# A change to a kernel

A Trainium2 kernel in raw Bass. Each change is traced through the code before it is run; then its result is given, and at the end why.

## The inputs

From the reference program:

~~~python
D_MODEL = 1024
BATCH = 1
SEQ = 512
DEPTH = 2
N_EVEN = (DEPTH + 1) // 2
N_ODD = DEPTH // 2
NORM_EPS = 1e-6
SSD_HEAD_DIM = 64
SSD_HEADS = 16
SSD_GROUPS = 2
SSD_HEADS_PER_GROUP = SSD_HEADS // SSD_GROUPS
SSD_STATE = 128
SSD_CHUNK = 128
CONV_WIDTH = 4
D_SSM = SSD_HEADS * SSD_HEAD_DIM
CONV_DIM = D_SSM + 2 * SSD_GROUPS * SSD_STATE
GLA_HEADS = 4
GLA_KEY_DIM = D_MODEL // 2
GLA_VAL_DIM = D_MODEL
GLA_HEAD_K = GLA_KEY_DIM // GLA_HEADS
GLA_HEAD_V = GLA_VAL_DIM // GLA_HEADS
GLA_GATE_RANK = 16
GLA_GATE_NORM = 16.0
GLA_CHUNK = 64
IN_SIZES = (D_SSM, CONV_DIM, SSD_HEADS, GLA_KEY_DIM, GLA_KEY_DIM, GLA_VAL_DIM, GLA_VAL_DIM, GLA_GATE_RANK)
IN_COLS = sum(IN_SIZES)
MIX_WIDTH = D_SSM + GLA_VAL_DIM
MLA_HEADS = 16
MLA_NOPE = 64
MLA_ROPE = 32
MLA_V = 64
MLA_Q_RANK = 384
MLA_KV_RANK = 256
ROPE_THETA = 10000.0
ATTN_BLOCK = 128
FFN_HIDDEN = -(-(8 * D_MODEL) // (3 * 256)) * 256
CHUNK = 64
N_MIXERS = 2
RET_HEADS = 4
RET_QK_DIM = 256
RET_V_DIM = 512
EPS = 1e-6
def setup_inputs(seed=0):
    out = dict(first_inputs(seed))
    for name, value in second_inputs(seed + 1).items():
        if name != "x":
            out[name + "_2"] = value
    return out
def setup_inputs(seed=0):
    import zlib
    import numpy as np
    out = dict(_drawn_inputs(seed))
    spreads = {}
    factors = {'ssd_norm': 3.488,
     'gla_norm': 5.521,
     'mix_norm_odd': 8.0,
     'q_lora_norm': 8.0,
     'kv_lora_norm': 8.0,
     'q_nope_norm': 8.0,
     'q_rope_norm': 8.0,
     'k_nope_norm': 8.0,
     'k_rope_norm': 8.0,
     'mix_norm_2': 3.027,
     'ffn_norm_2': 4.25,
     'ret_out_norm_2': 6.954,
     'sb_q_norm_2': 108.08,
     'sb_k_norm_2': 105.608}
    for name, (base, spread) in spreads.items():
        noise = np.random.default_rng([zlib.crc32(name.encode()), seed]).standard_normal(out[name].shape)
        drawn = base * np.exp(spread * noise) if base else spread * noise
        out[name] = jnp.asarray(drawn.astype(out[name].dtype))
    for name, factor in factors.items():
        out[name] = (out[name] * factor).astype(out[name].dtype)
    return out
~~~

## The kernel

This version passes the check below. Parts that the changes do not touch are left out, as marked.

~~~python
import itertools
from contextlib import ExitStack
import concourse.bass as bass
from concourse import mybir
ALU = mybir.AluOpType
ACT = mybir.ActivationFunctionType
F32 = mybir.dt.float32
F32R = mybir.dt.float32r
I32 = mybir.dt.int32
AX_X = mybir.AxisListType.X
P = 128
T = 512
TB = T // P
D = 1024
KD = D // P
# ... lines 16 to 18 left out
HALF = HID // P // 2
# ... lines 20 to 84 left out
def weight_chunks(i, layers):
    import numpy as np
    out = []
    def add(a):
        k, n = a.shape[0] // P, a.shape[1]
        out.append(a.reshape(k, P, n).transpose(1, 0, 2).reshape(P, k * n))
    def residual(w):
        for t in range(4):
            add(w[:, 256 * t:256 * t + 256])
# ... lines 94 to 160 left out
STAGE_WIDTHS = {"ssd": [384] + [2048] * 14, "gla": [2048] * 16, "mla": [2048, 1280, 2048] + [1088] * 8 + [2048] * 4,
                "ret": [2048] * 32, "sb": [2048, 1024] * 8 + [2048] * 4}
FFN_WIDTHS = ([2048] * HALF + [HALF * P] * KD) * 2
# ... lines 164 to 174 left out
STAGE_CHUNKS = {"ssd": 11 + 4, "gla": 12 + 4, "mla": 11 + 4, "ret": 32, "sb": 20,
                "ffn0": 38, "ffn1": 38, "ffn2": 38, "ffn3": 38}
def vector_params(i):
    import numpy as np
    def tiles(v):
# ... lines 180 to 185 left out
    p["norm_l1"] = tiles(i["mix_norm_even"][0])
    p["norm_ffn0"] = tiles(i["ffn_norm"][0])
    p["norm_mla"] = tiles(i["mix_norm_odd"][0])
    p["norm_ffn1"] = tiles(i["ffn_norm"][1])
    p["norm_ret"] = tiles(i["mix_norm_2"][0])
    p["norm_ffn2"] = tiles(i["ffn_norm_2"][0])
    p["norm_sb"] = tiles(i["mix_norm_2"][1])
    p["norm_ffn3"] = tiles(i["ffn_norm_2"][1])
    p["conv_w"] = i["conv_w"][0].reshape(4, 12, P).transpose(2, 1, 0).reshape(P, 48)
    p["conv_b"] = tiles(i["conv_b"][0])
    p["dt_bias"] = pad(i["dt_bias"][0])
    p["a_log"] = pad(i["a_log"][0])
    p["d_skip"] = tiles(np.repeat(i["d_skip"][0], 64))
    p["ssd_norm"] = tiles(i["ssd_norm"][0])
    p["gk_b"] = tiles(i["gla_gk_b"][0])
    p["gla_norm"] = tiles(i["gla_norm"][0])
    p["q_lora"] = tiles(i["q_lora_norm"][0])
    p["kv_lora"] = tiles(i["kv_lora_norm"][0])
# ... lines 204 to 206 left out
    p["ret_norm"] = tiles(i["ret_out_norm_2"][0].reshape(-1))
# ... lines 208 to 213 left out
def build_program(nc, x_in, weights, general_in, param_in, phase_in, out, general_at, param_at, phase_at, layers):
    n_chunks = weights.shape[0]
    first_chunk, n = {}, 0
    for name in layers:
        first_chunk[name] = n
        n += STAGE_CHUNKS[name]
    with ExitStack() as stack:
        def sb(name, shape, dt=F32):
# ... lines 222 to 224 left out
        x = sb("x", [P, KD, T])
        h_hi = sb("h_hi", [P, KD, T], F32R)
        h_lo = sb("h_lo", [P, KD, T], F32R)
        a_hi = sb("a_hi", [P, HALF, T], F32R)
        a_lo = sb("a_lo", [P, HALF, T], F32R)
        raw = sb("raw", [P, 2, CHUNK])
        w_hi = sb("w_hi", [P, 2, CHUNK], F32R)
        w_lo = sb("w_lo", [P, 2, CHUNK], F32R)
        gen = sb("gen", [P, general_in.shape[1]])
        par = sb("par", [P, param_in.shape[1]])
        scratch_len = (nc.sbuf_bytes_remaining() if callable(nc.sbuf_bytes_remaining) else nc.sbuf_bytes_remaining) // 4 - 72
        scr = sb("scr", [P, scratch_len])
        ps = stack.enter_context(nc.psum_tensor("ps", [P, 8, T], F32))
# ... lines 238 to 260 left out
        s_split = sem("chunk_split")
        s_used = sem("chunk_used")
# ... lines 263 to 269 left out
        s_res = sem("x_tile_updated")
# ... lines 271 to 273 left out
        s_mix = sem("mixer_output_ready")
        s_out = sem("output_stored")
        norm_of, res_before, mix_before, ffn_before = {}, {}, {}, {}
        n_norm = n_res = n_mix = n_ffn = 0
        for name in layers:
            res_before[name], mix_before[name], ffn_before[name] = n_res, n_mix, n_ffn
# ... lines 280 to 283 left out
            n_mix += {"ssd": 8, "gla": 8, "mla": 8, "ret": 16, "sb": 8}.get(name, 0)
            n_ffn += 2 if name.startswith("ffn") else 0
        phase_order = [name for name in layers if name in phase_at]
        gain_of = {"ssd": "norm_l1", "gla": "norm_l1", "ffn0": "norm_ffn0", "mla": "norm_mla", "ffn1": "norm_ffn1",
                   "ret": "norm_ret", "ffn2": "norm_ffn2", "sb": "norm_sb", "ffn3": "norm_ffn3"}
        def has_norm(name):
            return name != "gla" or "ssd" not in layers
        def late_rstd(name):
            return name.startswith("ffn") or name == "sb"
        def norm_bank(name):
# ... lines 294 to 299 stand in the diff
        def product(pe, out_ap, terms, ready=None):
            n = 3 * len(terms)
            i = 0
            for t, (lh, ll, rh, rl) in enumerate(terms):
                if ready and t in ready:
                    pe.wait_ge(*ready[t])
                for a, b in ((lh, rh), (lh, rl), (ll, rh)):
                    mm = pe.matmul(out_ap, a, b, start=(i == 0), stop=(i == n - 1))
                    i += 1
            return mm
        def weight(slot, kb, ncols, k, c0, n, base=0):
            s = slice(base + k * ncols + c0, base + k * ncols + c0 + n)
            return w_hi[:, slot, s], w_lo[:, slot, s]
        def features(pe, out_ap, slot, ncols, c0, n, kb=KD, base=0, hi=h_hi, lo=h_lo, k0=0,
# ... lines 314 to 321 stand in the diff
                    for i, (a, b) in enumerate(((wh, hi[:, k, :]), (wh, lo[:, k, :]), (wl, hi[:, k, :]))):
                        mm = pe.matmul(ps[:, bank, :], a, b, start=(k == 0 and i == 0), stop=(k == KD - 1 and i == 2))
            return mm
        def tokens(pe, out_ap, slot, ncols, c0, n, tb):
            s = slice(tb * P, (tb + 1) * P)
            terms = []
            for k in range(KD):
                wh, wl = weight(slot, KD, ncols, k, c0, n)
                terms.append((h_hi[:, k, s], h_lo[:, k, s], wh, wl))
# ... lines 331 to 429 left out
        m_pt = take(4 * T, kb=4)
# ... lines 431 to 461 left out
        RW = [T - kb * P for kb in range(TB)]
        RO = [sum(RW[:kb]) for kb in range(TB)]
# ... lines 464 to 471 left out
        SBW = [T - kb * P for kb in range(TB)]
# ... lines 473 to 479 left out
        k_v = take(T)
        k_l = take(2 * SBN, e=2)
        k_o = take(T)
        k_gain = take(1)
        k_z = [ps[:, 3 * e:3 * e + 3, :].rearrange("p b n -> p (b n)") for e in range(2)]
        k_hi, k_lo = [a[:, 8:11, :].rearrange("p k n -> p (k n)") for a in (a_hi, a_lo)]
# ... lines 486 to 489 left out
        s_kvc, s_kvt, s_kv = sem("sb_v_copied"), sem("sb_v_turned"), sem("sb_v_tokens")
        s_kz, s_kl, s_ksp, s_klt, s_kw = (sem("sb_z"), sem("sb_log"), sem("sb_softplus_split"), sem("sb_log_weight"),
                                          sem("sb_weight"))
        s_ko, s_kod = sem("sb_o"), sem("sb_pair_done")
        block = stack.enter_context(nc.Block())
        @block.sync
        def _(sp):
            sp.dma_start(x[:, :, :], x_in).then_inc(s_x, 16)
            for at, n_pairs, pair in chunk_runs(layers):
                with sp.Fori(at, at + n_pairs) as i:
                    for slot, width in enumerate(pair):
                        sp.wait_ge(s_split, 2 * i + slot + 1)
                        sp.dma_start(raw[:, slot, 0:width],
                                     weights[bass.ds(2 * i + slot, 1), :, 0:width].rearrange("a p n -> p (a n)"))\
                          .then_inc(s_raw[slot], 16)
            sp.wait_ge(s_res, 8 * n_res + 2)
# ... lines 506 to 510 left out
        def _(pool):
            pool.sem_inc(s_split, 2)
            for at, n_pairs, pair in chunk_runs(layers):
                with pool.Fori(at, at + n_pairs) as i:
                    for slot, width in enumerate(pair):
                        pool.wait_ge(s_raw[slot], 16 * i + 16)
                        pool.wait_ge(s_used, 2 * i + slot + 1)
                        pool.sem_inc(s_begun, 1)
                        for piece in pieces(width):
                            ins = pool.tensor_copy(w_hi[:, slot, piece], raw[:, slot, piece])
                        ins.then_inc(s_hi, 1)
                        pool.wait_ge(s_hi, 2 * i + slot + 1)
                        for piece in pieces(width):
                            ins = pool.tensor_tensor(w_lo[:, slot, piece], raw[:, slot, piece],
                                                     w_hi[:, slot, piece].bitcast(F32), ALU.subtract)
                        ins.then_inc(s_split, 1)
        @block.tensor
        def _(pe):
            pe.sem_inc(s_used, 2)
            pe.wait_ge(s_gen, 32)
            def norm(name):
                n, bank = norm_of[name], norm_bank(name)
                pe.wait_ge(s_acc, n + 1)
                pe.matmul(ps[:, bank, :], ones, norm_sq[:, 0, :], start=True, stop=False)
                for k in (KD - 2, KD - 1):
                    pe.wait_ge(s_sq, 8 * n + k + 1)
                    mm = pe.matmul(ps[:, bank, :], ones, norm_sq[:, k, :], start=False, stop=(k == KD - 1))
                mm.then_inc(s_mean, 1)
            def chunk_split(c):
                pe.wait_ge(s_split, c + 3)
            def h_ready(name):
                return {k: (s_h, 8 * norm_of[name] + k + 1) for k in range(KD)}
            def ffn(name):
                n = ffn_before[name]
                for half in range(2):
                    c0 = first_chunk[name] + 19 * half
                    u0 = HALF * (n + half)
                    def hidden(m, b, slot, ready=None):
                        chunk_split(c0 + m)
                        pe.wait_ge(s_ffn, u0 + m + 1)
                        if ready:
                            features2(pe, (b, 2 + b), slot, ready).then_inc(s_used, 1)
                            return
                        features(pe, ps[:, b, :], slot, 256, 0, P)
                        features(pe, ps[:, 2 + b, :], slot, 256, P, P).then_inc(s_used, 1)
# ... lines 556 to 558 left out
                    with pe.Fori(0, HALF // 2) as i:
                        for j in range(2):
                            hidden(2 * i + 1 + j, (1 + j) % 2, (c0 + 1 + j) % 2)
                    pe.wait_ge(s_ffn, u0 + HALF + 1)
                    ready = {HALF - 1: (s_ffn, u0 + HALF + 2)}
                    c1 = c0 + HALF
                    r0 = 8 * (res_before[name] + half)
                    with pe.Fori(0, KD // 2) as i:
                        for j in range(2):
# ... lines 568 to 580 stand in the diff
                for r in range(2):
                    chunk_split(c0 + 1 + r)
                    features(pe, ps[:, 1 + 2 * r, :], (c0 + 1 + r) % 2, 256, 0, P)
                    features(pe, ps[:, 2 + 2 * r, :], (c0 + 1 + r) % 2, 256, P, P).then_inc(s_used, 1)
                pe.wait_ge(s_cum, 1)
                for w, src in enumerate((d_dt, d_cum)):
                    for tb in range(TB):
                        mm = pe.transpose(ps[:, 5, (w * TB + tb) * 16:(w * TB + tb) * 16 + 16],
# ... lines 589 to 608 left out
                def proj(u, j, half):
                    if half == 0:
                        chunk_split(c0 + 3 + u)
# ... lines 612 to 630 left out
                def mix(u, j):
                    ahead = j < 3
# ... lines 633 to 640 left out
                    if ahead:
# ... lines 642 to 649 left out
                    if ahead:
                        proj(u + 1, j + 1, 1).then_inc(s_used, 1)
                    y_head(u, 0)
                    if ahead:
                        sum_spread(2 * u + 2)
                    y_head(u, 1)
                with pe.Fori(0, 2) as g:
                    pe.wait_ge(s_bcur, g + 1)
                    proj(4 * g, 0, 0)
                    proj(4 * g, 0, 1).then_inc(s_used, 1)
                    for j in range(4):
                        mix(4 * g + j, j)
# ... lines 662 to 666 left out
            def gla(c0):
# ... lines 668 to 673 left out
                def slot(hd, r):
                    return (c0 + 3 * hd + r) % 2
                def proj_qk(hd):
                    chunk_split(c0 + 3 * hd)
                    pe.wait_ge(s_gqk, hd + 1)
                    features(pe, ps[:, 0, :], slot(hd, 0), 256, 0, P)
                    features(pe, ps[:, 1, :], slot(hd, 0), 256, P, P).then_inc(s_used, 1)
                def proj_v(hd, tb):
                    if tb == 0:
                        chunk_split(c0 + 3 * hd + 1)
                        pe.wait_ge(s_gv, hd + 1)
                    return tokens(pe, ps[:, 2 + tb // 2, (tb % 2) * 256:(tb % 2) * 256 + 256], slot(hd, 1), 256, 0, 256, tb)
                def proj_g(hd):
                    chunk_split(c0 + 3 * hd + 2)
                    pe.wait_ge(s_ggs, hd + 1)
                    features(pe, ps[:, 4, :], slot(hd, 2), 256, 0, P)
                    features(pe, ps[:, 5, :], slot(hd, 2), 256, P, P).then_inc(s_used, 1)
                def mix(hd, ahead):
# ... lines 692 to 702 left out
                    if ahead:
# ... lines 704 to 719 left out
                    if ahead:
                        mm.then_inc(s_used, 1)
# ... lines 722 to 743 left out
                mm.then_inc(s_used, 1)
# ... lines 745 to 747 left out
            def mla(c0):
                chunk_split(c0)
                features2(pe, (0, 1), c0 % 2, h_ready("mla")).then_inc(s_used, 1)
                chunk_split(c0 + 1)
                features(pe, ps[:, 2, :], (c0 + 1) % 2, 160, 0, P)
                features(pe, ps[0:32, 3, :], (c0 + 1) % 2, 160, P, 32).then_inc(s_used, 1)
                chunk_split(c0 + 2)
                features(pe, ps[:, 4, :], c0 % 2, 256, 0, P)
                features(pe, ps[:, 5, :], c0 % 2, 256, P, P).then_inc(s_used, 1)
                pe.wait_ge(s_mpre, 1)
                for k in range(5):
                    bank = 6 if k < 3 else 7
# ... lines 760 to 763 left out
                def proj_q(u, j, e, ready=None):
                    if e == 0:
                        chunk_split(c0 + 3 + u)
                    features(pe, ps[b96, e, :], (c0 + 3 + j) % 2, 192, 96 * e, 96, kb=3,
                             ready=ready)
# ... lines 769 to 774 left out
                def proj_v(u, j):
# ... lines 776 to 780 left out
                    mm.then_inc(s_used, 1)
# ... lines 782 to 815 left out
                def pair(u, j, ahead, further):
                    for s in range(8):
# ... lines 818 to 826 left out
                        if ahead and s == 2:
# ... lines 828 to 830 left out
                        if ahead and s == 4:
                            means(u + 1)
                    weighted(u, 1)
                    if ahead:
# ... lines 835 to 855 left out
                with pe.Fori(0, 3) as i:
# ... lines 857 to 860 left out
            def ret(c0, half):
                pe.wait_ge(s_res, 8 * (res_before["ret"] + half) + 2)
                def head(j):
                    hd = 2 * half + j
                    c = c0 + 6 * j
                    slot = [(c0 + r) % 2 for r in range(6)]
                    chunk_split(c)
                    pe.wait_ge(s_rg, 2 * hd + 1)
                    features2(pe, (0, 1), slot[0], h_ready("ret")).then_inc(s_used, 1)
                    chunk_split(c + 1)
                    features(pe, ps[:, 2, :], slot[1], 256, 0, P)
                    pe.wait_ge(s_rr, hd + 1)
                    features(pe, ps[:, 3, :], slot[1], 256, P, P).then_inc(s_used, 1)
                    pe.wait_ge(s_rp, 4 * hd + 1)
                    pe.wait_ge(s_rsq, 4 * hd + 1)
                    for r in range(2):
                        chunk_split(c + 2 + r)
                        for tb in range(TB):
                            mm = tokens(pe, ps[:, 4 + 2 * r + tb // 2, (tb % 2) * 256:(tb % 2) * 256 + 256],
                                        slot[2 + r], 256, 0, 256, tb)
                        mm.then_inc(s_used, 1)
                    for r in range(2):
                        chunk_split(c + 4 + r)
                        pe.wait_ge(s_rq, 2 * hd + r + 1)
                        features(pe, ps[:, 2 * r, :], slot[4 + r], 256, 0, P)
                        features(pe, ps[:, 2 * r + 1, :], slot[4 + r], 256, P, P).then_inc(s_used, 1)
                    pe.wait_ge(s_rv, 2 * hd + 2)
                    for kb in range(TB):
                        if kb > 1:
                            pe.wait_ge(s_rp, 4 * hd + kb)
                        for k in range(2):
                            mm = pe.matmul(ps[:, 4 + kb % 2, 0:RW[kb]], r_k[:, k, kb * P:(kb + 1) * P],
                                           r_q[:, k, kb * P:T], start=(k == 0), stop=(k == 1))
# ... lines 894 to 899 left out
                    for v in range(4):
                        if v > 1:
                            pe.wait_ge(s_rsq, 4 * hd + v)
                        for kb in range(TB):
                            mm = pe.matmul(ps[:, 6 + v % 2, kb * P:T], r_v[:, kb, v * P:(v + 1) * P],
                                           r_p[:, RO[kb]:RO[kb] + RW[kb]], start=(kb == 0), stop=(kb == TB - 1),
# ... lines 906 to 910 left out
                with pe.Fori(0, 2) as j:
                    head(j)
            def stick(c0):
                halves = [slice(64 * e, 64 * e + 64) for e in range(2)]
                kb_order = (0, 1, 3, 2)
                def proj_q(w):
                    chunk_split(c0 + 2 * w)
                    pe.wait_ge(s_kv, w)
                    features(pe, ps[:, 6, :], c0 % 2, 256, 0, P).then_inc(s_kpq, 1)
                def proj_k(w):
                    pe.wait_ge(s_kod, w)
                    features(pe, ps[:, 7, :], c0 % 2, 256, P, P).then_inc(s_used, 1)
# ... lines 923 to 926 left out
                def proj_v(w, part):
                    if part == 0:
                        chunk_split(c0 + 2 * w + 1)
                        pe.wait_ge(s_kln, w + 1)
                    for k in range(4 * part, 4 * part + 4):
                        wh, wl = weight((c0 + 1) % 2, KD, P, k, 0, P)
                        for i, (a, b) in enumerate(((wh, h_hi[:, k, :]), (wh, h_lo[:, k, :]), (wl, h_hi[:, k, :]))):
                            mm = pe.matmul(ps[:, 6, :], a, b, start=(k == 0 and i == 0), stop=(k == KD - 1 and i == 2))
                    if part == 1:
                        mm.then_inc(s_used, 1)
# ... lines 937 to 942 left out
                def scores(u):
                    pe.wait_ge(s_kqn, u + 1)
                    for kb in kb_order:
                        for e, r in enumerate(halves):
                            if kb == 0:
                                pe.wait_ge(s_kw, 2 * u + e + 1)
                            pe.matmul(k_z[e][:, SBO[kb]:SBO[kb] + SBW[kb]], k_k[r, kb * P:(kb + 1) * P],
                                      k_q[r, kb * P:T], start=(kb != 3), stop=False, skip_group_check=True)
                    for e in range(2):
                        for kb in kb_order:
                            mm = pe.matmul(k_z[e][:, SBO[kb]:SBO[kb] + P], k_ident, k_mask, start=False, stop=True,
                                           skip_group_check=True)
                        mm.then_inc(s_kz, 1)
                def later_sums(u, e):
                    pe.wait_ge(s_ksp, 2 * u + e + 1)
                    for kb in range(TB):
                        for k2 in range(kb, TB):
                            for a in (k_hi, k_lo):
                                mm = pe.matmul(k_z[e][:, SBO[kb] + (k2 - kb) * P:SBO[kb] + SBW[kb]],
                                               k_later if k2 == kb else k_ones, a[:, SBO[k2]:SBO[k2] + SBW[k2]],
# ... lines 963 to 977 stand in the diff
                def pair(u, ahead):
                    scores(u)
# ... lines 980 to 988 stand in the diff
                        proj_v(u + 1, 1)
                    weighted(u, ahead)
                    if ahead:
                        turn_v(u + 1)
                chunk_split(c0)
                features2(pe, (6, 7), c0 % 2, h_ready("sb")).then_inc(s_used, 1)
                norm("sb")
# ... lines 996 to 999 left out
                with pe.Fori(0, 7) as i:
                    pair(i, True)
                pair(7, False)
            for name in layers:
                if has_norm(name) and not late_rstd(name):
                    norm(name)
                if name.startswith("ffn"):
                    ffn(name)
                elif name == "ret":
                    for half in range(2):
                        c0 = first_chunk[name] + 16 * half
                        ret(c0, half)
# ... lines 1012 to 1018 stand in the diff
        def _(act):
            act.dma_start(gen[:, :], general_in).then_inc(s_gen, 16)
            act.dma_start(par[:, :], param_in).then_inc(s_gen, 16)
            act.wait_ge(s_x, 16)
            act.wait_ge(s_gen, 32)
            LN_EXP = "natural_log_exp_and_others"
            def settled():
# ... lines 1026 to 1032 left out
            def load_phase(name):
                act.wait_ge(s_res, 8 * res_before[name] + 2)
                act.dma_start(phase_buf[:, 0:phase_len[name]], phase_in[name]).then_inc(s_phase, 16)
            def norm(name):
                n = norm_of[name]
                act.preload_act_table_set(LN_EXP)
                for k in range(KD):
                    act.wait_ge(s_res, 8 * (res_before[name] - 1) + k + 3 if res_before[name] else 2)
                    act.activation(norm_sq[:, k, :], x[:, k, :], ACT.Square).then_inc(s_sq, 1)
                    if late_rstd(name):
                        act.activation(h_hi[:, k, :], x[:, k, :], ACT.Copy, scale=param(gain_of[name], k)).then_inc(s_hh, 1)
# ... lines 1044 to 1049 left out
                for k in range(KD):
                    act.wait_ge(s_hn, 8 * early.index(name) + k + 1)
                    act.activation(h_hi[:, k, :], norm_tmp[:, k % 4, :], ACT.Copy).then_inc(s_hh, 1)
            def ffn(name):
                for half in range(2):
# ... lines 1055 to 1059 left out
                    with act.Fori(0, HALF // 2) as i:
                        for j in range(2):
                            hidden(2 * i + 1 + j, (1 + j) % 2)
            def wait_used(c):
                act.wait_ge(s_used, c + 3)
            def ssd(c0):
# ... lines 1066 to 1086 left out
                with act.Fori(0, 2) as g:
# ... lines 1088 to 1104 left out
            def gla(c0):
# ... lines 1106 to 1126 left out
                def mix(hd):
# ... lines 1128 to 1136 left out
                with act.Fori(0, 4) as i:
                    evac(i)
                    mix(i)
            def mla(c0):
                for n, (bank, k) in enumerate(((0, 0), (1, 1), (2, 2), (4, 3), (5, 4))):
                    wait_used(c0 + (0, 0, 1, 2, 2)[n])
                    act.activation(m_c[:, k, :], ps[:, bank, :], ACT.Copy)
                    act.activation(m_csq[:, k, :], ps[:, bank, :], ACT.Square)
# ... lines 1145 to 1231 left out
            def stick(c0):
# ... lines 1233 to 1243 left out
                def v_tokens(w):
                    act.wait_ge(s_kvt, w + 1)
                    act.wait_ge(s_ko, w + 1)
                    act.activation(k_v, ps[:, 6, :], ACT.Copy).then_inc(s_kv, 1)
# ... lines 1248 to 1257 left out
                def pair(u, ahead):
                    logs(u, 0)
                    logs(u, 1)
                    if ahead:
# ... lines 1262 to 1265 left out
                    if ahead:
# ... lines 1267 to 1270 left out
                with act.Fori(0, 7) as i:
                    pair(i, True)
                pair(7, False)
            for name in layers:
# ... lines 1275 to 1280 left out
                elif name == "ret":
                    for half in range(2):
                        ret(first_chunk[name] + 16 * half, half)
                else:
                    {"ssd": ssd, "gla": gla, "mla": mla, "sb": stick}[name](first_chunk[name])
        @block.vector
        def _(dve):
            for s in (s_ffn, s_res, s_kw, s_convo, s_z, s_y4, s_ysum, s_mp, s_mT):
                dve.sem_inc(s, 2)
            for s in (s_xdt, s_prev, s_dec, s_y, s_gcopy,
# ... lines 1291 to 1293 left out
                      s_klt, s_kod, s_ko):
# ... lines 1295 to 1297 left out
            def wait_used(c):
                dve.wait_ge(s_used, c + 3)
# ... lines 1300 to 1304 left out
            def split(hi, lo, src):
                dve.drain()
                dve.tensor_copy(hi, src)
                dve.drain()
                return dve.tensor_tensor(lo, src, hi.bitcast(F32), ALU.subtract)
            def squares_added(n, k):
                dve.wait_ge(s_sq, 8 * n + k + 1)
                ins = settled().tensor_tensor(norm_sq[:, 0, :], norm_sq[:, 0, :], norm_sq[:, k, :], ALU.add)
                if k == KD - 3:
                    ins.then_inc(s_acc, 1)
            def gained_lo(name, k):
                dve.wait_ge(s_hh, 8 * norm_of[name] + k + 1)
                settled().scalar_tensor_tensor(h_lo[:, k, :], x[:, k, :], param(gain_of[name], k), h_hi[:, k, :].bitcast(F32),
                                               ALU.mult, ALU.subtract).then_inc(s_h, 1)
            def tile_done(name, k):
# ... lines 1320 to 1323 left out
                if 0 < k < KD - 2:
                    squares_added(norm_of[name], k)
            def norm(name):
                n = norm_of[name]
                if n == 0:
                    for k in range(KD):
                        tile_done(name, k)
                dve.wait_ge(s_rstd, n + 1)
                def split_lo(k):
                    dve.wait_ge(s_hh, 8 * n + k + 1)
                    dve.tensor_tensor(h_lo[:, k, :], norm_tmp[:, k % 4, :], h_hi[:, k, :].bitcast(F32), ALU.subtract)\
                        .then_inc(s_h, 1)
                for k in range(KD):
# ... lines 1337 to 1342 left out
                split_lo(KD - 1)
            def ffn(name):
                for half in range(2):
                    c0 = first_chunk[name] + 19 * half
                    u0 = HALF * (ffn_before[name] + half)
                    def hidden(m, b):
# ... lines 1349 to 1355 left out
                        hi = a_hi[:, bass.ds(m, 1), :].rearrange("p a t -> p (a t)")
                        lo = a_lo[:, bass.ds(m, 1), :].rearrange("p a t -> p (a t)")
                        split(hi, lo, ffn_a).then_inc(s_ffn, 1)
# ... lines 1359 to 1361 left out
                    with dve.Fori(0, HALF // 2) as i:
                        for j in range(2):
                            hidden(2 * i + 1 + j, (1 + j) % 2)
                    c1 = c0 + HALF
                    following = norm_after(name) if half else None
                    for k in range(KD):
                        wait_used(c1 + k)
                        dve.tensor_tensor(x[:, k, :], ps[:, 4 + k % 2, :], x[:, k, :], ALU.add).then_inc(s_res, 1)
# ... lines 1370 to 1381 stand in the diff
                dve.wait_ge(s_convo, n + 1)
                acc = c_acc[:, slot, :]
                w = [param("conv_w", 4 * tile + i) for i in range(4)]
                dve.tensor_scalar(acc, ps[:, bank, :], w[3], None, ALU.mult)
                for s in range(1, 4):
                    ins = settled().scalar_tensor_tensor(acc[:, s:], ps[:, bank, 0:T - s], w[3 - s], acc[:, s:],
                                                         ALU.mult, ALU.add)
                ins.then_inc(s_conv, 1)
            def ssd(c0):
# ... lines 1391 to 1393 left out
                dve.scalar_tensor_tensor(d_dt[r, :], d_raw[r, :], 0.0, d_t2[r, :], ALU.max, ALU.add)
                settled().tensor_scalar(d_t1[r, :], d_dt[r, :], d_a[r, 0:1], -1.0, ALU.mult, ALU.mult)
                settled().tensor_tensor_scan(d_cum[r, :], phase_const("ssd", "reset128")[r, :], d_t1[r, :], 0.0,
                                             ALU.mult, ALU.add).then_inc(s_cum, 1)
# ... lines 1398 to 1437 left out
                def pair(g, u, j):
# ... lines 1439 to 1450 left out
                    for tb in range(1, TB - 1):
                        dve.drain()
                        for e in range(2):
                            s = slice(64 * e, 64 * e + 64)
                            ins = dve.scalar_tensor_tensor(prev[:, tb, s], prev[:, tb - 1, s],
                                                           d_cd[:, tb, bass.ds(2 * u + e, 1)],
                                                           ps[:, 5, tb * P + 64 * e:tb * P + 64 * e + 64],
                                                           ALU.mult, ALU.add)
# ... lines 1459 to 1469 left out
                    dve.scalar_tensor_tensor(y4[:, j, :], ssd_x[j % 2], param("d_skip", u), ps[:, 7, :],
                                             ALU.mult, ALU.add)
                    settled().tensor_tensor(y4[:, j, :], y4[:, j, :], z_s[:, j % 2, :], ALU.mult).then_inc(s_y4, 1)
                with dve.Fori(0, 2) as g:
# ... lines 1474 to 1479 left out
                    for j in range(4):
# ... lines 1481 to 1484 left out
                        split(tile_of(a_hi, 4 * g + j), tile_of(a_lo, 4 * g + j), c_acc[:, 0, :]).then_inc(s_mix, 1)
                    dve.drain().then_inc(s_gcopy, 1)
            def gla(c0):
                dve.wait_ge(s_phase, 16 * (phase_order.index("gla") + 1))
                dve.wait_ge(s_gk, 1)
                for hh in range(GLA_HEADS):
                    dve.tensor_scalar(g_x[:, hh * T:(hh + 1) * T], ps[:, hh, :], param("gk_b", hh), None, ALU.add)
# ... lines 1492 to 1496 left out
                for hh in range(GLA_HEADS):
                    ins = dve.tensor_tensor_scan(g_cum[:, hh, :], phase_const("gla", "reset64"),
                                                 g_x[:, hh * T:(hh + 1) * T], 0.0, ALU.mult, ALU.add)
# ... lines 1500 to 1512 left out
                def mix(hd):
# ... lines 1514 to 1537 left out
                    for v in range(2):
# ... lines 1539 to 1543 left out
                        split(tile_of(a_hi, 2 * hd + v), tile_of(a_lo, 2 * hd + v), g_o[:, v, :]).then_inc(s_mix, 1)
# ... lines 1545 to 1548 left out
            def mla(c0):
# ... lines 1550 to 1555 left out
                for k in range(5):
# ... lines 1557 to 1559 left out
                    split(h_hi[:, k, :], h_lo[:, k, :], m_c[:, k, :]).then_inc(s_mh, 1)
# ... lines 1561 to 1566 left out
                for e in range(2):
                    ins = dve.tensor_tensor(m_k[64:96, e, :], m_kx[64:96, :], m_csq[64:96, 3, :], ALU.add)
# ... lines 1569 to 1576 left out
                def heads_ready(u):
# ... lines 1578 to 1585 left out
                    settled().tensor_tensor(m_q[b96, :, :], m_sq[b96, 0:2, :], m_t[b96, :, :], ALU.add)\
                        .then_inc(s_mq, 1)
                def maxima(u, s):
# ... lines 1589 to 1592 left out
                    dve.tensor_tensor(diag, diag, const("causal"), ALU.add)
# ... lines 1594 to 1605 left out
                def pair_out(u):
                    dve.drain()
                    dve.wait_ge(s_moT, u + 1)
                    dve.tensor_copy(m_of, ps[:, 7, :])
                    split(tile_of(a_hi, u), tile_of(a_lo, u), m_of).then_inc(s_mix, 1)
                    dve.drain().then_inc(s_mod, 1)
                def pair(u, last_out, ahead):
                    maxima(u, 0)
                    for s in range(8):
                        if s < 7:
                            maxima(u, s + 1)
                        if s == 0 and last_out:
                            pair_out(u - 1)
                        if ahead and s == 6:
                            q_normed(u + 1)
                    if ahead:
# ... lines 1622 to 1626 left out
                with dve.Fori(0, 6) as i:
                    pair(i + 1, True, True)
                pair(7, True, False)
                pair_out(7)
            def ret(c0, half):
# ... lines 1632 to 1635 left out
                def head(j):
                    hd = 2 * half + j
                    c = c0 + 6 * j
                    for r, dst in enumerate((r_q, r_k)):
# ... lines 1640 to 1647 left out
                        dve.tensor_tensor(dst[:, 1, :], dst[:, 1, :], r_t[:, 1, :], ALU.add).then_inc(s_rq, 1)
                    for kb in range(TB):
                        dve.wait_ge(s_rs, 4 * hd + kb + 1)
                        dve.tensor_tensor(r_p[:, RO[kb]:RO[kb] + RW[kb]], ps[:, 4 + kb % 2, 0:RW[kb]],
                                          phase_buf[:, bass.ds(decay_at + T * hd, RW[kb])], ALU.mult).then_inc(s_rp, 1)
                    dve.wait_ge(s_rr, hd + 2)
                    dve.wait_ge(s_rg, 2 * hd + 3)
                    for v in range(4):
# ... lines 1656 to 1660 left out
                        split(tile_of(a_hi, 4 * j + v), tile_of(a_lo, 4 * j + v), r_oo[v]).then_inc(s_mix, 1)
                    dve.drain().then_inc(s_rdone, 1)
                with dve.Fori(0, 2) as j:
                    head(j)
            def stick(c0):
                settled().tensor_scalar(k_gain, param("sb_q"), 0.125, None, ALU.mult)
                dve.wait_ge(s_phase, 16 * (phase_order.index("sb") + 1))
                for dst, name in ((k_ident, "sb_ident"), (k_mask, "sb_mask"), (k_ones, "sb_ones"), (k_later, "sb_later")):
                    dve.tensor_copy(dst, phase_const("sb", name))
# ... lines 1670 to 1683 left out
                    dve.scalar_tensor_tensor(k_k, k_k, param("sb_k"), k_r[:, 1, :], ALU.mult, ALU.mult)\
                        .then_inc(s_kqn, 1)
                def softplus(u, e):
                    dve.wait_ge(s_kl, 2 * u + e + 1)
                    dve.scalar_tensor_tensor(k_l[:, e, :], k_z[e][:, 0:SBN], 0.0, k_l[:, e, :], ALU.max, ALU.add)
                def softplus_split(u, e):
                    dve.drain()
                    dve.wait_ge(s_klt, 2 * u + e + 1)
# ... lines 1692 to 1701 stand in the diff
                        pair_out(u - 1)
                    softplus(u, 0)
                    softplus_split(u, 0)
                    if ahead:
                        raw(u + 1, 0)
                    softplus(u, 1)
                    if ahead:
                        raw(u + 1, 1)
                    softplus_split(u, 1)
                    if ahead:
                        qk_normed(u + 1)
                        v_scaled(u + 1)
                dve.wait_ge(s_rstd, norm_of["sb"] + 1)
                raw(0, 0, True)
                raw(0, 1, True)
                qk_normed(0)
                v_scaled(0)
                pair(0, False, True)
# ... lines 1720 to 1726 stand in the diff
                if name.startswith("ffn"):
                    ffn(name)
                elif name == "ret":
                    for half in range(2):
                        ret(first_chunk[name] + 16 * half, half)
# ... lines 1732 to 1738 stand in the diff
    from concourse.bass_utils import run_bass_kernel_spmd as run
    i = {k: np.asarray(v) for k, v in inputs.items()}
    general, *phases = constants()
    phases = dict(zip(("ssd", "gla", "mla", "ret", "sb"), phases))
    phases = {k: v for k, v in phases.items() if k in LAYERS}
    params = vector_params(i)
    general_at, _ = columns(general)
    param_at, _ = columns(params)
    phase_at = {k: columns(v)[0] for k, v in phases.items()}
    arrays = {
        "x_in": i["x"][0].reshape(T, KD, P).transpose(2, 1, 0),
# ... lines 1750 to 1758 left out
    out = nc.dram_tensor("x_out", (P, KD, T), F32, kind="ExternalOutput").ap()
# ... lines 1760 to 1763 left out
~~~

## The check

Each version is built for the chip and then run in the instruction-level simulator with its race detector on. The run must end, and the outputs must be finite and agree with the reference within bounds. A version can fail by a data race, a semaphore race, a deadlock, NaN or inf, wrong values, a read of memory that it has not written, or a refusal by the build. The simulator fills memory that was never written with NaN and refuses most reads of bytes that still belong to an earlier tile.

## Change 1, to the kernel above

~~~diff
--- before.py
+++ after.py
@@ -294,6 +294,8 @@
             return 0 if name == "sb" else 6
         normed = [name for name in layers if has_norm(name)]
         early = [name for name in normed if not late_rstd(name)]
+        def left_tiles(name):
+            return (7,) if name in ("sb",) else None
         def norm_after(name):
             at = layers.index(name) + 1
             return layers[at] if at < len(layers) and has_norm(layers[at]) else None
@@ -314,8 +316,8 @@
                      ready=None):
             return product(pe, out_ap, [(*weight(slot, kb, ncols, k, c0, n, base), hi[:, k0 + k, :], lo[:, k0 + k, :])
                                         for k in range(kb)], ready)
-        def features2(pe, banks, slot, ready, hi=h_hi, lo=h_lo):
-            for k in range(KD):
+        def features2(pe, banks, slot, ready, hi=h_hi, lo=h_lo, tiles=range(KD)):
+            for k in tiles:
                 pe.wait_ge(*ready[k])
                 for half, bank in enumerate(banks):
                     wh, wl = weight(slot, KD, 256, k, half * P, P)
@@ -568,13 +570,20 @@
                             chunk_split(c1 + 2 * i + j)
                             pe.wait_ge(s_res, r0 + 2 * i + j + 1)
                             features(pe, ps[:, 4 + j, :], (c1 + j) % 2, P, 0, P, kb=HALF, hi=a_hi, lo=a_lo, ready=ready).then_inc(s_used, 1)
-            def residual(c0, r, mix):
+            def residual_begun(name, tiles):
+                c0, mix = first_chunk[name] + STAGE_CHUNKS[name] - 4, mix_before[name] + 8
+                if tiles[0] == 0:
+                    chunk_split(c0)
+                features2(pe, (6, 7), c0 % 2, {k: (s_mix, mix - 7 + k) for k in tiles}, a_hi, a_lo, tiles)
+            def residual(c0, r, mix, left=None):
                 ready = {k: (s_mix, mix - 7 + k) for k in range(8)}
-                with pe.Fori(0, 2) as i:
-                    for j in range(2):
-                        chunk_split(c0 + 2 * i + j)
-                        pe.wait_ge(s_res, 8 * r + 4 * i + 2 * j + 2)
-                        features2(pe, (4, 5), (c0 + j) % 2, ready, a_hi, a_lo).then_inc(s_used, 1)
+                for c in range(4):
+                    begun = c == 0 and left
+                    if not begun:
+                        chunk_split(c0 + c)
+                        pe.wait_ge(s_res, 8 * r + 2 * c + 2)
+                    features2(pe, (6, 7) if begun else (4, 5), (c0 + c) % 2, ready, a_hi, a_lo,
+                              begun or range(KD)).then_inc(s_used, 1)
             def ssd(c0):
                 chunk_split(c0)
                 features(pe, ps[0:48, 0, :], c0 % 2, 48, 0, 48, ready=h_ready("ssd")).then_inc(s_used, 1)
@@ -963,15 +972,14 @@
                                                start=False, stop=True, skip_group_check=True)
                     mm.then_inc(s_klt, 1)
                 def weighted(u, ahead):
+                    bank = 7 if ahead else 0
                     pe.wait_ge(s_kv, u + 1)
                     if ahead:
                         pe.wait_ge(s_kr, u + 2)
-                    else:
-                        pe.wait_ge(s_kod, u + 1)
                     pe.wait_ge(s_kw, 2 * u + 4)
                     for kb in range(TB):
                         for e, r in enumerate(halves):
-                            mm = pe.matmul(ps[r, 7, kb * P:T], k_v[:, kb * P + 64 * e:kb * P + 64 * e + 64],
+                            mm = pe.matmul(ps[r, bank, kb * P:T], k_v[:, kb * P + 64 * e:kb * P + 64 * e + 64],
                                            k_l[:, e, SBO[kb]:SBO[kb] + SBW[kb]], start=(kb == 0), stop=(kb == TB - 1),
                                            skip_group_check=True)
                     mm.then_inc(s_ko, 1)
@@ -980,9 +988,13 @@
                     if ahead:
                         proj_q(u + 1)
                         proj_k(u + 1)
+                    else:
+                        pe.wait_ge(s_kv, u + 1)
+                        pe.wait_ge(s_kod, u + 1)
+                        residual_begun("sb", range(KD - 1))
+                    later_sums(u, 0)
+                    if ahead:
                         means(u + 1)
-                    later_sums(u, 0)
-                    if ahead:
                         proj_v(u + 1, 0)
                     later_sums(u, 1)
                     if ahead:
@@ -1012,7 +1024,8 @@
                         residual(c0 + 12, res_before[name] + half, mix_before[name] + 8 * (half + 1))
                 else:
                     {"ssd": ssd, "gla": gla, "mla": mla, "sb": stick}[name](first_chunk[name])
-                    residual(first_chunk[name] + STAGE_CHUNKS[name] - 4, res_before[name], mix_before[name] + 8)
+                    residual(first_chunk[name] + STAGE_CHUNKS[name] - 4, res_before[name], mix_before[name] + 8,
+                             left_tiles(name))
             if n_chunks > n:
                 pe.wait_ge(s_split, n_chunks + 2)
         @block.scalar
@@ -1370,12 +1383,13 @@
                         if k:
                             tile_done(following, k - 1)
                     tile_done(following, KD - 1)
-            def residual(c0, following):
+            def residual(c0, following, begun=None):
                 for c in range(4):
                     wait_used(c0 + c)
                     for b in range(2):
                         k = 2 * c + b
-                        dve.tensor_tensor(x[:, k, :], ps[:, 4 + b, :], x[:, k, :], ALU.add).then_inc(s_res, 1)
+                        bank = 6 if begun and c == 0 else 4
+                        dve.tensor_tensor(x[:, k, :], ps[:, bank + b, :], x[:, k, :], ALU.add).then_inc(s_res, 1)
                     for b in range(2):
                         tile_done(following, 2 * c + b)
             def conv(bank, tile, n, slot):
@@ -1692,10 +1706,10 @@
                     dve.tensor_copy(k_hi[:, 0:SBN], k_l[:, e, :])
                     settled().tensor_tensor(k_lo[:, 0:SBN], k_l[:, e, :], k_hi[:, 0:SBN].bitcast(F32), ALU.subtract)\
                         .then_inc(s_ksp, 1)
-                def pair_out(u):
+                def pair_out(u, bank=7):
                     dve.drain()
                     dve.wait_ge(s_ko, u + 2)
-                    dve.tensor_copy(k_o, ps[:, 7, :]).then_inc(s_kod, 1)
+                    dve.tensor_copy(k_o, ps[:, bank, :]).then_inc(s_kod, 1)
                     split(tile_of(a_hi, u), tile_of(a_lo, u), k_o).then_inc(s_mix, 1)
                 def pair(u, last_out, ahead):
                     if last_out:
@@ -1720,7 +1734,7 @@
                 with dve.Fori(0, 6) as i:
                     pair(i + 1, True, True)
                 pair(7, True, False)
-                pair_out(7)
+                pair_out(7, 0)
             for name in layers:
                 if has_norm(name) and not late_rstd(name):
                     norm(name)
@@ -1732,7 +1746,7 @@
                         residual(first_chunk[name] + 16 * half + 12, norm_after(name) if half else None)
                 else:
                     {"ssd": ssd, "gla": gla, "mla": mla, "sb": stick}[name](first_chunk[name])
-                    residual(first_chunk[name] + STAGE_CHUNKS[name] - 4, norm_after(name))
+                    residual(first_chunk[name] + STAGE_CHUNKS[name] - 4, norm_after(name), left_tiles(name))
 def kernel(**inputs):
     import numpy as np
     import concourse.bacc as bacc
~~~

### Trace

1. The hunks in order.
   - `left_tiles(name)` is new and returns `(7,)` for `"sb"`, else None.
   - PE `features2` takes `tiles`, default `range(KD)`.
   - PE `residual_begun` is new: banks 6 and 7, chunk `c0`, `s_mix`. PE `residual` is unrolled over four chunks, and chunk 0 may use banks 6 and 7.
   - `weighted` takes bank 0 instead of 7 when `ahead` is false and loses its `s_kod` wait.
   - `pair` moves `means(u + 1)` behind `later_sums(u, 0)` and calls `residual_begun` in the last pair.
   - The PE call passes `left_tiles(name)`.
   - DVE `residual` reads bank 6 + b for chunk 0 when begun; `pair_out` takes a bank, and the last call passes 0. The DVE call passes `left_tiles`.

2. Unrolled `residual` without `left`. Old: `chunk_split(c0 + 2 * i + j)`, `s_res` at 8r+4i+2j+2, slot `(c0 + j) % 2`. With c = 2i+j the new thresholds are 8r+2, 8r+4, 8r+6, 8r+8, and the slots have the same parity. `begun` is None for c = 0 and False after, so `begun or range(KD)` gives eight tiles. ssd, gla, mla and ret are unchanged in effect.

3. Split accumulation for sb. `residual_begun("sb", range(KD - 1))` has tiles[0] = 0, so it waits for chunk `first_chunk + 16`. It runs k = 0..6, `start` true at k = 0, `stop` never. `residual` then gives `features2(..., (6, 7), ..., (7,))`: k = 7, start false, stop true at i = 2. Each bank gets all eight terms. `s_used` rises only after k = 7, so the weight slot cannot be refilled in between. The total of increments stays one per chunk. Is the chunk available that early? Chunk 15 is spent at `proj_v(7, 1)` in pair 6, and chunk 16 needs only the slot of chunk 14, so nothing later is needed.

4. Operands of the early part. Tile k waits for `s_mix >= mix - 7 + k`, which is mix_before + 1 .. mix_before + 7. Tiles 0..6 come from `pair_out(0..6)`, and `pair_out(6)` opens DVE `pair(7, True, False)`. It waits for `s_ko >= 8`. `weighted(6)` precedes PE pair 7 on the PE queue, so that can be met. The DVE then goes on to `softplus(7, 0)`; PE reaches `later_sums(7, 0)` after. No cycle. Do `k_hi` and `k_lo` overlap the read tiles? They are `a[:, 8:11, :]`, and the mixer tiles are 0..7; disjoint.

5. Banks 6 and 7 at that point. Bank 6 was last written by `turn_v(7)` and read by `v_tokens(7)`, which increments `s_kv` to 8; the new wait is `s_kv >= 8`. Bank 7 was last written by `weighted(6)` and read by `pair_out(6)`. `weighted` thresholds run with `pair_out(u)` waiting u+2, so `s_ko` and `s_kod` carry an offset of 1. After `pair_out(6)` `s_kod` is 8, and the new wait is `s_kod >= 8`. Could waiting for `s_kv` before `later_sums` hang the last pair? For u < 7, `proj_q(u + 1)` waits `s_kv >= u + 1` and `proj_k(u + 1)` waits `s_kod >= u + 1` at the same place. The last pair waits for the corresponding values, and `v_tokens(7)` itself needs only `s_kvt >= 8` and `s_ko >= 8`, both from pair 6. The ACT lines placing the call are left out.

6. Open groups in banks 6 and 7 while `later_sums(7, e)` and `weighted(7)` run. The first write banks 0..5 through `k_z`, the last bank 0. The Trainium skill's PSUM page says a starting matmul clears bits only in its own bank and written quadrants, so the partial sums in 6 and 7 survive.

7. `weighted(7, False)` in bank 0. Bank 0 is part of `k_z[0]`. Its readers for u = 7 are ACT logs, DVE softplus and the ACT weights. `pe.wait_ge(s_kw, 2 * u + 4)` is 18; `s_kw` starts at 2 and gets two per pair, so both heads of all eight pairs are done. `scores(u)` relies on the same counter at 2u+e+1 to overwrite `k_z[e]`. The softplus feeds the split which feeds the sums which feed the weights, so it is earlier too. Each half r covers partitions 0..63 or 64..127, columns 0..511 at kb = 0 with start: complete overwrite of the bank, so stale scores do not leak in. The removed `s_kod` wait guarded bank 7, which this call no longer touches.

8. DVE side. `pair_out(7, 0)` waits `s_ko >= 9`, reads `ps[:, 0, :]`, then splits into tile 7 and raises `s_mix`. PE `residual` k = 7 waits mix_before + 8. DVE then waits `s_used >= c0 + 3` and adds banks 6 and 7 into x tiles 0 and 1: bank 6 is half 0 and bank 7 is half 1, as in `features2`.

9. Chunk 1 uses banks 4 and 5, earlier part of `k_z[1]`. ACT's last read is covered by `s_kw >= 18`. It also waits `s_res >= 8r + 4`, base 2 plus the two tiles of chunk 0; DVE can deliver this without chunk 1. Chunks 2 and 3 wait 8r+6 and 8r+8 before reusing 4 and 5.

10. After sb comes ffn3, whose norm bank is 6 and whose hidden units use banks 0..3. Bank 6 was read by the add for tile 0, and PE has passed `s_res >= 8r + 8`. Bank 0 was read by the `k_o` copy; the split after it drains before the `s_mix` increment that PE awaited. Both are ordered.

11. The moved `means`. `later_sums(u, 0)` waits `s_ksp >= 2u + 1`, from DVE `softplus_split(u, 0)`, which stands before `raw(u + 1, 0)` and needs only ACT `logs(u, 0)` and `s_klt` from the previous pair. ACT logs come first in its pair as well. So the sums need nothing that `means(u + 1)` produces. `means` still precedes `proj_v(u + 1, 0)`, whose `s_kln >= u + 2` wait would otherwise be starved. For the ACT weights after the omitted block, both `means` and the first sums still arrive before PE needs the weights. The body of `means` and its square buffer are left out; columns 0..1279 of each `k_z` are taken, so the printed waits suggest bank 6 or 7 for it. Nothing printed shows a conflict with `k_hi` or `k_z`.

12. Weighing. No printed line gives a race, a cycle or a lost term. The riskiest new access is the early accumulation into banks 6 and 7, closed by `pe.wait_ge(s_kv, u + 1)` and `pe.wait_ge(s_kod, u + 1)`; next is bank 0, closed by `pe.wait_ge(s_kw, 2 * u + 4)`. Some risk remains in the omitted bodies around `means`. The forecast is that the version should pass.

Verdict before the run: it passes the check (chance of passing: 90 in 100).

### Result

The version passed the check. It also gave the right result on a Trainium2 chip.

## Why change 1 passed

A near version failed with a data race:

~~~text
PsumBankConflict: PSUM bank conflict (core 0): PE WRITE(ps) and the earlier Activation READ(ps) both use PSUM bank 6, partitions 0-31, and nothing orders them: the earlier instruction is Activation instruction #692 and engine PE is only synchronized with Activation instructions through #691.
Prior Instruction I-9813 : ACT Activation wait:S[sb_o]>=R[Activation_tmp_9809] out=[dt.float32@scr_set+6656:[[15522, 128], [1, 512]]] in=[dt.float32@ps_set+3072:[[4096, 128], [1, 512]], 0, 1, 0] func=ActivationFunctionType.Copy  update:S[sb_v_tokens]++1
[cut]
~~~

From that version to this one:

~~~diff
--- before.py
+++ after.py
@@ -990,4 +990,5 @@
                         proj_k(u + 1)
                     else:
+                        pe.wait_ge(s_kv, u + 1)
                         pe.wait_ge(s_kod, u + 1)
                         residual_begun("sb", range(KD - 1))
~~~

The riskiest access is the early write of banks 6 and 7. `residual_begun("sb", range(KD - 1))` starts these groups in the last pair, while ACT may still be in `v_tokens(7)`, which copies `ps[:, 6, :]` into `k_v`. `pe.wait_ge(s_kv, u + 1)` with u = 7 waits for 8, the increment attached to that copy.

The near version lacks only this line. Its message names a PE write and an ACT read of bank 6, and the ACT instruction waits on `sb_o` and updates `sb_v_tokens`, which is `v_tokens`. PE was synchronized only through #691, one short of #692. `pe.wait_ge(s_kod, u + 1)` cannot stand in: it follows the DVE copy of bank 7 and says nothing about this ACT read. The `s_kv` wait in `weighted` comes too late.

The rule is in the message and in the Trainium skill's PSUM page: two engines on one bank and quadrant must be ordered. Bank 7 is held by `s_kod` at 8. Moving the last `weighted` to bank 0 keeps it off the open sum, and `pe.wait_ge(s_kw, 2 * u + 4)`, 18, covers the earlier readers. The new wait makes no cycle, since `v_tokens(7)` needs only `s_ko` at 8 and `s_kvt` at 8, both reached in pair 6.

The trace in hindsight. The forecast was right. Step 5 decided it: it named `v_tokens(7)` as bank 6's last reader and closed it with `s_kv >= 8`, which the near version's failure confirms. Recounted values hold: `s_kod` 8 after `pair_out(6)`, `s_kw` 18, `s_ko` 9 for `pair_out(7, 0)`, `s_mix` thresholds mix_before + 1 to mix_before + 7 for the early tiles, `s_res` 8r + 4 for chunk 1. Steps 5 and 11 rested partly on left-out lines: the place of the ACT call and the body and bank of `means`. The pass settles both doubts for this version, and the chip result agrees.

To carry over. When an accumulation is started earlier in PSUM banks that another stage has just used, list the last reader of each bank separately and find a wait before the first matmul that covers that engine's read; a wait covering one bank's reader need not cover another's.
